# A change to a kernel

A Trainium2 kernel in Tile. Each change is traced through the code before it is run; then its result is given, and at the end why.

## The inputs

From the reference program:

~~~python
D_MODEL = 1024
BATCH = 1
SEQ = 256
DEPTH = 1
PLE_DIM = 256
CONV_WIDTH = D_MODEL // 2
CONV_HEADS = 8
CONV_K = 3
SGU_WIDTH = D_MODEL // 2
SGU_HEADS = 8
SGU_HEAD_DIM = SGU_WIDTH // SGU_HEADS
CHUNK = 128
MIX_WIDTH = CONV_WIDTH + SGU_WIDTH
IN_PROJ_WIDTH = 3 * CONV_WIDTH + 2 * SGU_WIDTH
N_GROUPS = 4
EXPERTS_PER_GROUP = 8
TOP_K_INNER = 2
D_EXPERT = D_MODEL // 2
EPS = 1e-6
CHUNK_2 = 64
CONV_DIM = D_MODEL // 2
CONV_WIDTH_2 = 31
N_HEADS = 8
HEAD_DIM = 64
ATT_DIM = N_HEADS * HEAD_DIM
QBLOCK = 128
D_FF = ((8 * D_MODEL + 3 * 256 - 1) // (3 * 256)) * 256
IN_COLS = 2 * CONV_DIM + 3 * ATT_DIM + 2 * D_MODEL
_drawn_inputs = setup_inputs
def setup_inputs(seed=0):
    out = dict(first_inputs(seed))
    for name, value in second_inputs(seed + 1).items():
        if name != "x":
            out[name + "_2"] = value
    return out
def setup_inputs(seed=0):
    import zlib
    import numpy as np
    out = dict(_drawn_inputs(seed))
    spreads = {}
    factors = {'b_group': 2.791,
     'b_router': 3.754,
     'g_ple': 6.17,
     'conv_ln_b_2': 5.093,
     'b_conv_branch_2': 2.992}
    for name, (base, spread) in spreads.items():
        noise = np.random.default_rng([zlib.crc32(name.encode()), seed]).standard_normal(out[name].shape)
        drawn = base * np.exp(spread * noise) if base else spread * noise
        out[name] = __import__('jax').numpy.asarray(drawn.astype(out[name].dtype))
    for name, factor in factors.items():
        out[name] = (out[name] * factor).astype(out[name].dtype)
    return out
~~~

## The kernel

This version passes the check below. Parts that the changes do not touch are left out, as marked.

~~~python
from contextlib import ExitStack
import concourse.bass as bass
import concourse.tile as tile
from concourse import mybir
from concourse._compat import with_exitstack
F32 = mybir.dt.float32
F32R = mybir.dt.float32r
BF = mybir.dt.bfloat16
I32 = mybir.dt.int32
U32 = mybir.dt.uint32
AF = mybir.ActivationFunctionType
OP = mybir.AluOpType
AX = mybir.AxisListType
# ... lines 14 to 24 stand in the diff
WARM2 = 36
# ... lines 26 to 38 stand in the diff
TAPS = 2
AHEAD = 7
WIDE = ((4, 6, 9, 12, 15), (4, 6, 7, 10, 14, 15, 20, 21, 25, 26))
SOON = 2
F4 = (1, 2, 0, 1)
PLE_AUTO = (0,)
# ... lines 45 to 55 stand in the diff
PK = {}
_n = 0
for _name, _w in (("g_mix", 8), ("w_conv", 12), ("g_sgu", 4), ("dw", 124), ("dw_b", 4), ("ln_g", 4), ("ln_b", 4),
                  ("mix_pre", 8), ("ffn_pre", 8), ("g_ple", 8), ("g_ffn", 8), ("g_fin", 8), ("wr", 288)):
    PK[_name] = _n
    _n += _w
NPK = _n
# ... lines 63 to 72 stand in the diff
        self.nc = nc
        self.raw_pools = [p for p, n in raw_pools]
        self.room = [n for p, n in raw_pools]
        self.parts, self.bufs, self.grown = [part_pool], UNIT_BUFS, 0
        self.chunks, self.units, self.later, self.owed = [], [], [], []
        self.loaded = self.split = self.taken = self.done = 0
        self.room_aside, self.limit = {}, None
    def add(self, src, a, b, cuts, pool=0, gain=None, aside=None, apart=False):
        c = Chunk(src, a, b, pool, gain)
        c.aside, c.apart = aside, not self.chunks or apart
        for cut in cuts:
# ... lines 84 to 89 stand in the diff
        self.units.append(u)
    def load(self, n=1000):
        while n and self.loaded < len(self.chunks):
            c = self.chunks[self.loaded]
# ... lines 94 to 102 stand in the diff
                self.room[c.pool] -= 1
                self.fetch(c, self.raw_pools[c.pool].tile([128, 2048], F32, name="raw"))
            n -= 1
# ... lines 106 to 111 stand in the diff
        elif len(c.src.shape) == 4:
            t = t.rearrange("p (a s b) -> p a s b", a=c.a, s=c.src.shape[2])
            for s in range(c.src.shape[2]):
                self.nc.sync.dma_start(t[:, :, s, :], c.src[:, :, s, :])
        else:
            self.nc.sync.dma_start(raw, c.src)
        for u in c.units:
            u.raw = raw[:, u.a0:u.a0 + u.na, u.b0:u.b0 + u.nb]
    def spare(self, name, tiles):
        self.room_aside[name] = tiles
        self.load()
    def free(self, c):
        if not c.aside:
            self.room[c.pool] += 1
        self.load()
    def grow(self, pool):
        self.parts.append(pool)
        self.grown, self.first = self.split, self.taken
    def split_to(self, n):
        nc = self.nc
        while self.split < min(n, self.limit or len(self.units)):
            u = self.units[self.split]
            p = self.parts[0]
            if len(self.parts) > 1 and (self.split - self.grown) // UNIT_BUFS % 2 == 0:
# ... lines 136 to 142 stand in the diff
                u.hi = hi[:, 0:n_].rearrange("p (a b) -> p a b", a=u.na)
                u.lo = lo[:, 0:n_].rearrange("p (a b) -> p a b", a=u.na)
                if c.gain is None:
                    nc.scalar.copy(u.hi, u.raw)
                    nc.vector.tensor_tensor(u.lo, u.raw, u.hi.bitcast(F32), OP.subtract)
                else:
                    for k in range(u.na):
                        g = c.gain(u.a0 + k)
# ... lines 151 to 157 stand in the diff
            self.free(c)
        self.owed = []
        self.split_to(self.done + self.bufs)
        self.flush()
    def get(self, hold=False):
        if not hold:
            self.done = self.taken
        if len(self.parts) > 1 and self.taken - self.first >= GROW_AT:
            self.bufs = min(self.bufs + 1, 2 * UNIT_BUFS)
# ... lines 167 to 175 stand in the diff
            f()
    def defer(self, f):
        self.later.append(f)
@with_exitstack
def block_kernel(ctx: ExitStack, tc: tile.TileContext, x, pT, pk, rows, brow, wsT, bsp, w_in, w_out,
                 w_gate, w_up, w_down, w_ple_gate, w_ple_proj, w_in_2, w_cb, w_ab, w_out_2,
                 w_ffn_up, w_ffn_down, out, dbg=None):
    nc = tc.nc
    consts = ctx.enter_context(tc.tile_pool(name="consts", bufs=1))
    rawa = ctx.enter_context(tc.tile_pool(name="rawa", bufs=RAW_A))
    partp = ctx.enter_context(tc.tile_pool(name="partp", bufs=UNIT_BUFS))
    small = ctx.enter_context(tc.tile_pool(name="small", bufs=4))
    mp = ctx.enter_context(tc.tile_pool(name="mp", bufs=1))
    moe = ExitStack()
    xp = ctx.enter_context(tc.tile_pool(name="xp", bufs=1))
    rawb = moe.enter_context(tc.tile_pool(name="rawb", bufs=RAW_B))
    ex = moe.enter_context(tc.tile_pool(name="ex", bufs=1))
# ... lines 193 to 196 left out
    def rows_of(w, k0, nk, c0, n):
        return w[k0 * 128:(k0 + nk) * 128, c0:c0 + n].rearrange("(k p) f -> p k f", p=128)
    def gain(name, k0):
        return lambda a: pc(name, k0 + a)
    gm4 = consts.tile([128, 8], F32, name="gm4")
    ws = Stream(nc, [(rawa, RAW_A), (rawb, RAW_B)], partp)
    ring = [RING]
    def add(src, a, b, cuts, gain=None, late=False, apart=False):
        pool, aside = 0, ASIDES.get(len(ws.chunks))
        if not late and not aside:
            pool = 0 if ring[0] % (RAW_A + RAW_B) < RAW_A else 1
            ring[0] += 1
        return ws.add(src, a, b, cuts, pool, gain, aside, apart)
    halves2 = [(0, 2, 0, 512), (2, 2, 0, 512)]
    full2 = [(0, 1, 0, 1024), (1, 1, 0, 1024)]
    for c0 in (2048, 1536, 512, 1024, 0):
        for k0 in (0, 4):
# ... lines 214 to 244 stand in the diff
            src = w2[:, k0:k0 + 4, :, a, :] if c0 is None else rows_of(w_in_2, k0, 4, c0, 512)
            add(src, 4, 512, halves2, late=True)
    for w in (w_ab, w_cb):
        for c0 in (0, 512):
            add(rows_of(w, 0, 4, c0, 512), 4, 512, halves2, late=True)
    for k0 in (0, 2, 4, 6):
        add(rows_of(w_out_2, k0, 2, 0, 1024), 2, 1024, full2, late=True)
# ... lines 252 to 258 left out
    xt = [consts.tile([128, 1024], F32, name=f"x{t}") for t in range(2)]
# ... lines 260 to 265 left out
    jp = consts.tile([128, 128], F32, name="jp")
    nc.gpsimd.iota(jp, pattern=[[1, 128]], base=0, channel_multiplier=-1, allow_small_or_imprecise_dtypes=True)
    mhalf = consts.tile([128, 8], F32, name="mhalf")
    nc.vector.memset(mhalf, -0.5)
    ident = consts.tile([128, 128], F32, name="ident")
    nc.vector.tensor_scalar(ident, jp, 0.0, None, op0=OP.is_equal)
    ident_bf = consts.tile([128, 128], BF, name="ident_bf")
# ... lines 273 to 282 left out
    def square(ss, src, on_vector=False):
# ... lines 284 to 306 left out
    def across(ps, ds):
        for t in range(2):
            nc.tensor.matmul(ps[:, t * 128:(t + 1) * 128], nones, ds[t], start=True, stop=True, skip_group_check=True)
        rb = mp.tile([128, 256], F32, name="rb", tag="rb")
# ... lines 311 to 314 left out
    def four(ap, n=4):
        return ap.rearrange("p (i t) -> p i t", i=n)
# ... lines 317 to 322 left out
    def flip(t, h, ps, hi, lo, src=None, gain=None):
# ... lines 324 to 335 left out
        return [blocks(mp.tile([128, 2, 8, 128], F32R, name=n, tag=n)) for n in ("hi", "lo")]
    def split(hi, lo, src):
        nc.scalar.copy(hi, src)
        nc.vector.tensor_tensor(lo, src, hi.bitcast(F32), OP.subtract)
# ... lines 340 to 348 left out
    def tokens(ps, hi, lo, u, k0, first, last, ts=(0, 1), cs=None):
# ... lines 350 to 357 left out
    def passes(items, at={}, auto=(0, 1, 2, 3)):
# ... lines 359 to 370 left out
    def columns(ps, hi, lo, k0s, first, last, at={}, auto=(0, 1, 2, 3)):
# ... lines 372 to 393 left out
        t = mp.tile([128, 1024], F32, name="gain", tag="gain")
        nc.sync.dma_start(t, row(i))
        return t
    def half_of(c):
        return slice(512 * c, 512 * c + 512)
    cr = mp.tile([128, 2, NE + 1], F32, name="cr")
    comb = cr[:, :, 0:NE]
    R2 = [cr[:, t, NE:NE + 1] for t in range(2)]
    rp = xp.tile([128, 2, NE], F32, name="rp")
# ... lines 403 to 411 stand in the diff
        sa_ = xp.tile([128, 2048], F32, name="xga", tag="xga")
        S0, S1 = sa_[:, 0:1024], sa_[:, 1024:2048]
        S2, S3 = [xp.tile([128, 1024], F32, name=tag, tag=tag) for tag in ("xgb0", "xgb1")]
        def tp():
            return psa.tile([128, 512], F32, name="tp", tag="tp", bufs=2)
        def banks(*tags):
            return [psa.tile([128, 512], F32, name="bank", tag=tag) for tag in tags]
        warm(tp(), WARM)
        hi, lo = parts()
# ... lines 421 to 431 left out
        RB = {}
# ... lines 433 to 438 left out
        gfb = gain_row(0)
# ... lines 440 to 442 left out
        def v_post(t):
            nc.scalar.activation(gv[:, t, :], pv[t], AF.Gelu_apprx_tanh, scale=RA[t])
            st = small.tile([128, 6], F32, name="st")
# ... lines 446 to 453 left out
        def spread():
            rb = across(tp(), RB["d"])
            rb2 = ap_.tile([128, 256], F32, name="rb2")
            nc.vector.tensor_mul(rb2, rb, rb)
            RB[1], RB[2] = rb, rb2
        passes(by_rows([[b] for b in pv], hi, lo, (0, 2, 4, 6), True, True),
               {(0, 2): second, (0, 3): lambda: ws.defer(lambda: v_post(0))})
# ... lines 461 to 470 stand in the diff
        for n in range(1, 4):
            over_n = small.tile([128, 1], F32, name="over")
            nc.vector.tensor_scalar(over_n, p1, 32.0 * n, -32.0, op0=OP.is_gt, op1=OP.mult)
            nc.vector.tensor_add(sid1, sid1, over_n)
        i32 = ap_.tile([128, NE], F32, name="i32")
        nc.vector.tensor_scalar(i32, iota1[:, 0:NE], -1.0, None, op0=OP.add)
        wr = ap_.tile([128, 8, 36], F32, name="wr")
        nc.vector.tensor_tensor(wr, pc("wr", 0, 288).rearrange("p (k e) -> p k e", k=8),
                                pc("g_ffn", 0, 8)[:, :, None].to_broadcast([128, 8, 36]), OP.mult)
# ... lines 480 to 490 left out
        gu, csb, z = four(S3), four(S2), four(S1)
# ... lines 492 to 496 left out
        nc.gpsimd.affine_select(wst, wst, pattern=[[0, 8], [1, 128]], compare_op=OP.is_ge, fill=0.0, base=0,
                                channel_multiplier=-1)
# ... lines 499 to 509 left out
        ysgu = [blocks(ex.tile([128, 2, 4, 128], F32R, name=n)) for n in ("p0", "p1")]
# ... lines 511 to 534 left out
        yc = four(S2)
        yconv = []
        def b_post():
            for n in range(2):
                nc.vector.tensor_mul(yc[:, 2 * n:2 * n + 2], cv[:, 2 * n:2 * n + 2], four(pb[n], 2))
            yb = xp.tile([128, 2, 2, 4, 128], F32R, name="yconv", tag="xga")
# ... lines 541 to 546 stand in the diff
            cs = half_of(c)
            nc.vector.tensor_add(xt[t][:, cs], xt[t][:, cs], po[t][c])
# ... lines 549 to 570 stand in the diff
                     for t in range(2)]
                for t in range(2):
                    f(t, o[t])
                return o
            for t in range(2):
                nc.vector.scalar_tensor_tensor(l40[t][:, 0:36], lgt[t][:, 0:36], R2[t], brt, op0=OP.mult, op1=OP.add)
# ... lines 577 to 585 left out
            eoh = each("eoh", [2, NE], lambda t, o: nc.vector.tensor_tensor(
                o, i32[:, None, :].to_broadcast([128, 2, NE]), ei[t][:, 0:2, None].to_broadcast([128, 2, NE]),
                OP.is_equal))
            for t in range(2):
                nc.vector.tensor_add(mask[:, t, :], eoh[t][:, 0, :], eoh[t][:, 1, :])
            return top, et, eoh
# ... lines 592 to 599 stand in the diff
        for i in range(4):
            us.append(ws.get(hold=i > 0))
            tokens(po, *yconv, us[i], i, False, i == 3, (0,))
        at = {(0, 1): lambda: flip_x1(0, 0), (0, 2): lambda: flip_x1(0, 1), (0, 3): lambda: logits(0, 0),
# ... lines 604 to 607 left out
        for c in range(2):
            for i in range(4):
                tokens(po, *yconv, us[i], i, False, i == 3, (1,), (c,))
                if c and i < EARLY:
                    ws.done += 1
                    ws.advance()
                if (c, i) in at:
                    at[c, i]()
# ... lines 616 to 623 stand in the diff
        ws.spare("xga", in_xga)
        flip_x1(1, 1, True)
        nc.scalar.activation(ap_.tile([128, 1], F32, name="exp"), ident[:, 0:1], AF.Exp)
        rsqrt_sum(SS[1], R2[1])
        gained(1)
# ... lines 629 to 635 stand in the diff
        nc.tensor.matmul(rk[:, 1, 0:NE], ones_bf, mask[:, 0, :], start=True, stop=False)
        nc.tensor.matmul(rk[:, 1, 0:NE], before_bf, mask[:, 1, :], start=False, stop=True)
        nc.tensor.matmul(rk[:, 2, 0:NE], ones_bf, mask[:, 0, :], start=True, stop=False)
        nc.tensor.matmul(rk[:, 2, 0:NE], ones_bf, mask[:, 1, :], start=False, stop=True)
        warm(wb, WARM3)
# ... lines 641 to 655 stand in the diff
            nc.vector.tensor_scalar(gs[:, 0:4], l40[t][:, 32:36], top[t][:, 0:1], None, op0=OP.subtract)
            nc.vector.tensor_tensor(gs[:, 5:6], et[t][:, 1:2], et[t][:, 0:1], OP.subtract)
            picks[t] = eoh[t], gs
        ws.advance()
        dump("x1", xt[0])
        dump("comb", comb)
        dump("rp", rp)
    psm = ctx.enter_context(tc.tile_pool(name="psm", bufs=1, space=PSUM))
# ... lines 664 to 679 stand in the diff
        nc.scalar.activation(gs[:, 5:6], gs[:, 5:6], AF.Exp)
    def weigh(t):
        eoh, gs = picks[t]
        nc.vector.scalar_tensor_tensor(gs[:, 6:7], gs[:, 5:6], 1.0, gs[:, 4:5], op0=OP.add, op1=OP.mult)
        nc.vector.reciprocal(gs[:, 6:7], gs[:, 6:7])
        nc.vector.tensor_tensor(gs[:, 7:8], gs[:, 6:7], gs[:, 5:6], OP.mult)
# ... lines 686 to 792 stand in the diff
            wt = ex.tile([128, 1024], F32, name="wt", tag="p0")
            dg = []
            for t in range(2):
                dg.append(small.tile([128, 128], F32, name="diag", bufs=2))
                nc.vector.tensor_scalar(dg[t], ident, R2[t], None, op0=OP.mult)
# ... lines 798 to 807 stand in the diff
            with tc.For_i(0, NE, 1) as i:
                with tc.If(nc.values_load(counts[0:1, 0:1], min_val=0, max_val=256) > SLOTS):
                    hid = [wk.tile([128, 2, 256], F32, name="ofh", tag=tag, bufs=1) for tag in ("asb", "bsb")]
                    for f in range(4):
                        ps = psm.tile([128, 2, 256], F32, name="ofa", tag="A")
# ... lines 813 to 823 left out
                    for c in range(4):
                        cs = slice(256 * c, 256 * c + 256)
                        nc.gpsimd.dma_start(w4, w_down[bass.ds(i, 1), :, cs].rearrange("o (k p) f -> p (o k) f", p=128))
                        for t in range(2):
# ... lines 828 to 831 left out
                            nc.vector.scalar_tensor_tensor(xt[t][:, cs], ps[:, 0:256], left[:, t, 0:1], xt[t][:, cs],
                                                           op0=OP.mult, op1=OP.add)
                for a, nxt in ((left, nxt), (counts, nxt[0:1, 0, :].bitcast(I32))):
                    nc.vector.tensor_copy(nxt[..., 1:NE], a[..., 1:NE])
                    nc.vector.tensor_copy(a[..., 0:NE - 1], nxt[..., 1:NE])
    PL = {}
# ... lines 838 to 952 stand in the diff
    add_y(1)
    pg = [[psm.tile([128, 512], F32, name="pg", tag=tag) for tag in tags] for tags in (("B", "y00"), ("y10", "P"))]
    R3 = {}
    def norms3():
        for t in range(2):
            R3[t] = rsqrt_sum(mean_sq(xt[t]))
# ... lines 959 to 1005 left out
    def bank(i):
        return psm.tile([128, 512], F32, name="bank", tag=("X", "A", "y00", "y10", "y01", "y11", "B", "P")[i])
# ... lines 1008 to 1034 left out
    def unit():
        u = ws.get()
        conv_some(CONV_N[at_unit[0]] if at_unit[0] < len(CONV_N) else 0)
        for f in steps.get(at_unit[0], ()):
            f()
        at_unit[0] += 1
        return u
    def group2(i):
        ps = bank2(i)
# ... lines 1044 to 1093 left out
        ps = group2(b)
# ... lines 1095 to 1142 left out
    def att_v(g):
        for i in range(2):
            pt = Z[g][i][1][:, 256:512]
            for odd in range(2):
# ... lines 1147 to 1149 left out
                hs = slice(h * 64, h * 64 + 64)
                nc.tensor.matmul(o, vt[0][:, hs], e[:, 0:2, i, :], start=True, stop=False, skip_group_check=True)
                nc.tensor.matmul(o[:, 128:256], vt[1][:, hs], e[:, 2, i, :], start=False, stop=True,
                                 skip_group_check=True)
# ... lines 1154 to 1158 left out
    for g, at in enumerate(ATT_AT):
# ... lines 1160 to 1168 left out
        ps = bank2(n % 2)
# ... lines 1170 to 1191 left out
        for n, src in enumerate((b3[0], b3[1], bias)):
# ... lines 1193 to 1274 left out
    def post_half(t, c, ps, gain, scale=True):
# ... lines 1276 to 1280 left out
    def post(t, pre=None, emit=None, late=None):
        ss, d = PD[t]
        if pre is None:
            r = rsqrt_sum(ss)
        else:
            q = small.tile([128, 2], F32, name="q")
            nc.vector.tensor_scalar(q[:, 0:1], ss[:, 0:1], ss[:, 1:2], pre[1], op0=OP.add, op1=OP.mult)
            nc.vector.tensor_scalar(q[:, 1:2], q[:, 0:1], EPS, None, op0=OP.add)
            r = small.tile([128, 1], F32, name="rstd")
            power(r, q[:, 1:2])
            if late:
                late()
            nc.vector.tensor_mul(r, r, pre[0])
        for c in range(2):
            cs = half_of(c)
            nc.vector.scalar_tensor_tensor(xt[t][:, cs], d[:, cs], r, xt[t][:, cs], op0=OP.mult, op1=OP.add)
            if emit:
                emit(c)
# ... lines 1299 to 1318 left out
    hi, lo = mhi, mlo
    fq = ctx.enter_context(tc.tile_pool(name="fq", bufs=2))
    pj = {jt: bank(b) for jt, b in (((0, 0), 4), ((1, 0), 5), ((0, 1), 6), ((1, 1), 7))}
# ... lines 1322 to 1331 left out
        ps = pj[j, t][:, 0:256].rearrange("p (i n) -> p i n", i=2)
# ... lines 1333 to 1343 left out
    py = [bank2(t) for t in range(2)]
    def down2(j):
        return [a.rearrange("p k (t f) -> p k t f", t=2) for a in HF[j]]
    for j in range(2, 12):
        if j < 11:
            ps = bank2(2 + j % 2)
            for i in range(4):
# ... lines 1351 to 1353 left out
                if j == 2 and i == 2:
                    rb = across(bank(7), ds)
# ... lines 1356 to 1379 left out
def layout(inputs):
# ... lines 1381 to 1386 left out
    def col(v):
        return v.reshape(-1, 128).T
    wr = np.concatenate([a["w_router"].transpose(1, 0, 2).reshape(1024, 32), a["w_group"]], axis=1)
    wr = wr.reshape(8, 128, 36).transpose(1, 0, 2).reshape(128, 288)
# ... lines 1391 to 1407 left out
def kernel(**inputs):
# ... lines 1409 to 1413 left out
    for name, a in layout(inputs).items():
        arrays[f"in_{name}_dram"] = a
        args.append(nc.dram_tensor(f"in_{name}_dram", a.shape, mybir.dt.from_np(a.dtype), kind="ExternalInput").ap())
    args.append(nc.dram_tensor("out_0_dram", (256, 1024), F32, kind="ExternalOutput").ap())
# ... lines 1418 to 1421 left out
~~~

## The check

Each version is built for the chip and then run in the instruction-level simulator with its race detector on. The run must end, and the outputs must be finite and agree with the reference within bounds. A version can fail by a data race, a semaphore race, a deadlock, NaN or inf, wrong values, a read of memory that it has not written, or a refusal by the build. The simulator fills memory that was never written with NaN and refuses most reads of bytes that still belong to an earlier tile. Tile gives a tile its slot at its first write; tiles of one tag take their slots in the order in which the code first writes them, while other ready work may be reordered; a deadlock over slots is found when the kernel is built. The race detector takes semaphore waits and drains, with what follows from them, as order. Queue order serves between TensorE's matmuls and transposes, except in the row-tile case below; on another engine it does not order a compute instruction's write after an earlier compute instruction's read, whatever the distance. It also counts as data races, when nothing orders them, two engines on one PSUM bank and 32-partition quadrant, reads included; two matmuls from different row tiles of one tiling mode into one bank and quadrant; and two Pool instructions in which different Q7 cores both read or both write the same 16 partitions, the cores being counted from each operand's start partition. A wait on an engine's compute instruction covers its earlier compute instructions. Most reads of SBUF or PSUM bytes last written under another tensor's name are refused, padding included.

## Change 1, to the kernel above

~~~diff
--- before.py
+++ after.py
@@ -14,11 +14,12 @@
 PSUM = bass.MemoryType.PSUM
 EPS = 1e-6
 NE = 32
-NP = 16
+NQ = 8
+PER = 4
 SLOTS = 32
 RAW_A = 4
 RAW_B = 8
-RING = 11
+RING = 4
 GROW_AT = 0
 UNIT_BUFS = 4
 WARM = 40
@@ -26,13 +27,10 @@
 WARM3 = 16
 WARM4 = 10
 WARM5 = 20
-APART = (0, (15, 1, 1))
 EARLY = 2
-NATIVE = ()
-DOWN_NATIVE = (1, 0, 1, 0)
-E0 = (2, 5, 4, 6)
-BEYOND_AT = 9
-ASIDES = {25: "p", 27: "xga"}
+BEYOND_AT = 4
+PROJ_AT = 6
+ASIDES = {22: "lo", 24: "p", 28: "part0", 29: "part1", 30: "part2", 31: "part3", 32: "xga"}
 CONV_N = (0, 0, 0, 0, 0, 0, 0, 5, 5, 3, 0, 5, 6, 4, 9, 4, 5, 6, 6, 0, 7, 3, 2, 4, 8, 6, 1, 10, 4, 6, 14, 6, 5, 6, 3, 8)
 PLE_AT = ((0, 3), (1, 0), (1, 2))
 GLU_AT = (4, 4)
@@ -45,11 +43,7 @@
 F5 = (1, 2)
 OUT_AUTO = ()
 CBN = 4
-LAST_ORDER = "gdpud"
 XT_AT = (5, 13)
-LAST_HID = (4, 0)
-PLE_TAGS = "XBXA"
-LAST_NATIVE = (1, 0, 0, 1)
 ATT_AT = ((14, 14, 14, 14, 18, 18, 22), (25, 25, 26, 27, 30, 30, 31))
 SIGMOIDS_AT = (28, 33)
 LN_AT = (32, 33, 34)
@@ -63,10 +57,10 @@
 class Chunk:
     def __init__(self, src, a, b, pool, gain):
         self.src, self.a, self.b, self.pool, self.gain = src, a, b, pool, gain
-        self.units, self.aside = [], None
+        self.units, self.aside, self.whole, self.rows = [], None, False, []
 class Unit:
-    def __init__(self, chunk, a0, na, b0, nb, native=False):
-        self.chunk, self.a0, self.na, self.b0, self.nb, self.native = chunk, a0, na, b0, nb, native
+    def __init__(self, chunk, a0, na, b0, nb):
+        self.chunk, self.a0, self.na, self.b0, self.nb = chunk, a0, na, b0, nb
         self.hi = self.lo = self.raw = None
 class Stream:
     def __init__(self, nc, raw_pools, part_pool):
@@ -84,6 +78,11 @@
             self.unit(c, cut)
         self.chunks.append(c)
         return c
+    def add_whole(self, src, n, pool=0, aside=None):
+        c = Chunk(src, n, 2048 // n, pool, None)
+        c.aside, c.whole = aside, True
+        self.unit(c, (0, n, 0, 2048 // n))
+        self.chunks.append(c)
     def unit(self, c, cut):
         u = Unit(c, *cut)
         c.units.append(u)
@@ -94,9 +93,12 @@
             if c.aside:
                 if c.aside not in self.room_aside:
                     return
-                for u, t in zip(c.units, self.room_aside[c.aside]()):
-                    u.raw = t.rearrange("p (a b) -> p a b", a=u.na)
-                    self.nc.sync.dma_start(u.raw, c.src[:, u.a0:u.a0 + u.na])
+                col = 0
+                for t in self.room_aside[c.aside]():
+                    w = t.shape[-1]
+                    self.nc.sync.dma_start(t, c.src[:, col:col + w])
+                    c.rows.extend(t[:, i:i + c.b] for i in range(0, w, c.b))
+                    col += w
             elif not self.room[c.pool]:
                 return
             else:
@@ -106,6 +108,10 @@
             self.loaded += 1
     def fetch(self, c, t):
         raw = t.rearrange("p (a b) -> p a b", a=c.a)
+        if c.whole:
+            self.nc.sync.dma_start(raw if len(c.src.shape) == 3 else t, c.src)
+            c.rows = [t[:, i:i + c.b] for i in range(0, 2048, c.b)]
+            return
         if c.apart:
             for u in c.units:
                 self.nc.sync.dma_start(raw[:, u.a0:u.a0 + u.na], c.src[:, u.a0:u.a0 + u.na])
@@ -136,7 +142,7 @@
                 p = self.parts[1]
             self.split += 1
             c = u.chunk
-            if not u.native:
+            if not c.whole:
                 n_ = u.na * u.nb
                 hi = p.tile([128, 1024], F32R, name="whi")
                 lo = p.tile([128, 1024], F32R, name="wlo")
@@ -151,7 +157,7 @@
                         nc.scalar.activation(u.hi[:, k], u.raw[:, k], AF.Identity, scale=g)
                         nc.vector.scalar_tensor_tensor(u.lo[:, k], u.raw[:, k], g, u.hi[:, k].bitcast(F32),
                                                        op0=OP.mult, op1=OP.subtract)
-                if u is c.units[-1] and not any(v.native for v in c.units):
+                if u is c.units[-1]:
                     self.free(c)
     def advance(self):
         for c in self.owed:
@@ -167,9 +173,16 @@
         self.advance()
         u = self.units[self.taken]
         self.taken += 1
-        if u is u.chunk.units[-1] and any(v.native for v in u.chunk.units):
-            self.owed.append(u.chunk)
         return u
+    def take(self, n):
+        for c in self.owed:
+            self.free(c)
+        self.owed = [u.chunk for u in self.units[self.taken:self.taken + n]]
+        self.taken += n
+        self.done = self.taken
+        self.split_to(self.done)
+        self.flush()
+        return [c.rows for c in self.owed]
     def flush(self):
         later, self.later = self.later, []
         for f in later:
@@ -214,31 +227,31 @@
             add(rows_of(w_in, k0, 4, c0, 512), 4, 512, halves2, gain("g_mix", k0))
     for k0 in (4, 6, 0, 2):
         add(rows_of(w_out, k0, 2, 0, 1024), 2, 1024, full2)
-    native = [(0, 2, 0, 512), (2, 2, 0, 512, True)]
-    def into(w, q):
-        for e in (2 * q, 2 * q + 1):
-            for k0 in (0, 4):
-                add(rows_of(w[e], k0, 4, 0, 512), 4, 512, native if len(ws.chunks) in NATIVE else halves2)
-    def down(q, c):
-        for e in (2 * q, 2 * q + 1):
-            add(rows_of(w_down[e], 0, 4, 512 * c, 512), 4, 512, native if (DOWN_NATIVE, LAST_NATIVE)[q == NP - 1][2 * c + e % 2] else halves2,
-                apart=(q, c, e % 2) in APART)
-    halves_of = {}
-    for q in range(NP):
-        last_pair = q == NP - 1
-        for step in LAST_ORDER if last_pair else "gdud" if q else "gu":
-            if step in "gu":
-                into((w_gate, w_up)[step == "u"], q)
-            elif step == "p":
-                add(rows_of(w_ple_proj, 0, 2, 0, 1024), 2, 1024, [(0, 2, 256 * i, 256) for i in range(4)])
-            else:
-                down(q - 1, halves_of.get(q, 0))
-                halves_of[q] = 1
-    down(NP - 1, 0)
-    down(NP - 1, 1)
+    def whole(src, n):
+        aside = ASIDES.get(len(ws.chunks))
+        if not aside:
+            pool = 0 if ring[0] % (RAW_A + RAW_B) < RAW_A else 1
+            ring[0] += 1
+        ws.add_whole(src, n, 0 if aside else pool, aside)
+    def rows_in(w, e, n):
+        return w[e].rearrange("(p k) f -> p (k f)", k=n)
+    for q in range(NQ):
+        es = range(PER * q, PER * q + PER)
+        if q == PROJ_AT:
+            whole(rows_of(w_ple_proj, 0, 2, 0, 1024), 2)
+        for w in (w_gate, w_up):
+            for s in range(2):
+                for e in es:
+                    whole(rows_in(w, e, 8)[:, 2048 * s:2048 * s + 2048], 4)
+        for s in range(2):
+            for e in es:
+                if q < NQ - 1:
+                    whole(rows_in(w_down, e, 4)[:, 2048 * s:2048 * s + 2048], 2)
+                else:
+                    whole(w_down[e].rearrange("(p k) f -> p k f", k=4)[:, :, 512 * s:512 * s + 512], 4)
     ws.limit = len(ws.units)
     for k0 in (0, 2, 4, 6):
-        add(rows_of(w_ple_gate, k0, 2, 0, 1024), 2, 1024, full2, gain("g_ple", k0), late=True, apart=k0 in APART)
+        add(rows_of(w_ple_gate, k0, 2, 0, 1024), 2, 1024, full2, gain("g_ple", k0), late=True)
     w2 = w_in_2[:, 0:1024].rearrange("(k p) (s a f) -> p k s a f", p=128, s=2, a=2)
     for c0, a in ((2048, 0), (None, 0), (1024, 0), (1536, 0), (None, 1), (2560, 0), (3072, 0), (3584, 0), (4096, 0)):
         for k0 in (0, 4):
@@ -403,9 +416,8 @@
     rp_bf = xp.tile([128, 2, NE], BF, name="rp_bf")
     most = mp.tile([1, 1], I32, name="most")
     counts = xp.tile([1, NE], I32, name="counts")
-    iota1 = xp.tile([128, 2 * SLOTS], F32, name="iota1")
+    iota1 = xp.tile([128, SLOTS], F32, name="iota1")
     sid1 = mp.tile([128, 1], F32, name="sid1")
-    pair = xp.tile([128, 64], F32, name="pair")
     with ExitStack() as pa:
         ap_ = pa.enter_context(tc.tile_pool(name="ap", bufs=1))
         psa = pa.enter_context(tc.tile_pool(name="psa", bufs=1, space=PSUM))
@@ -461,10 +473,7 @@
         ws.defer(lambda: v_post(1))
         before_bf = ap_.tile([128, 128], BF, name="before_bf")
         nc.vector.tensor_scalar(before_bf, jp, 0.0, None, op0=OP.is_gt)
-        for n in range(2):
-            nc.vector.scalar_tensor_tensor(pair[:, 32 * n:32 * n + 32], jp[:, 64 * n:64 * n + 32], -32.0,
-                                           ident[:, 64 * n:64 * n + 32], op0=OP.is_equal, op1=OP.add)
-        nc.gpsimd.iota(iota1, pattern=[[0, 2], [1, SLOTS]], base=1, channel_multiplier=0, allow_small_or_imprecise_dtypes=True)
+        nc.gpsimd.iota(iota1, pattern=[[1, SLOTS]], base=1, channel_multiplier=0, allow_small_or_imprecise_dtypes=True)
         p1 = small.tile([128, 1], F32, name="p1")
         nc.gpsimd.iota(p1, pattern=[[0, 1]], base=1, channel_multiplier=1, allow_small_or_imprecise_dtypes=True)
         nc.vector.tensor_copy(sid1, p1)
@@ -541,6 +550,7 @@
             yconv.extend(blocks(yb[:, n]) for n in range(2))
             split(*yconv, yc.rearrange("p k (t f) -> p k t f", t=2))
         ws.defer(b_post)
+        ws.spare("lo", lambda: [mp.tile([128, 2048], F32, name="aside", tag="lo")])
         po = [banks("q2", "q3"), banks("m0", "m1")]
         SS, TMP = {}, []
         def add_x1(t, c):
@@ -549,22 +559,20 @@
         def flip_x1(t, c, on_vector=False):
             ps = tp()
             flip_mm(xt[t], c, ps)
-            nc.scalar.copy(TMP[1][:, 4 * c:4 * c + 4, :], four(ps))
+            nc.scalar.copy(TMP[0][:, 4 * c:4 * c + 4, :], four(ps))
             if c == 0:
                 SS[t] = small.tile([128, 2], F32, name="ss")
             square(SS[t][:, c:c + 1], xt[t][:, half_of(c)], on_vector)
         def gained(t):
-            nc.vector.tensor_mul(TMP[0], xt[t], gfb)
-        def split_h2(t):
-            split(hh[0][:, t, :], hh[1][:, t, :], TMP[0])
-        hh = [mp.tile([128, 2, 1024], F32R, name=n, tag=n) for n in ("hi", "lo")]
+            nc.vector.tensor_mul(hh[:, t, :], xt[t], gfb)
+        hh = mp.tile([128, 2, 1024], F32, name="hh", tag="hi")
         mask = ap_.tile([128, 2, NE], BF, name="mask")
         lgt, picks = {}, {}
         def logits(t, c):
             if c == 0:
                 lgt[t] = banks(("q0", "q1")[t])[0]
             for k in range(4 * c, 4 * c + 4):
-                nc.tensor.matmul(lgt[t][:, 0:36], TMP[1][:, k, :], wr[:, k, :], start=(k == 0), stop=(k == 7))
+                nc.tensor.matmul(lgt[t][:, 0:36], TMP[0][:, k, :], wr[:, k, :], start=(k == 0), stop=(k == 7))
         def choose():
             def each(name, shape, f, dtype=F32):
                 o = [(xp if name == "eoh" else ap_).tile([128, *shape], dtype, name=f"{name}{t}")
@@ -592,8 +600,7 @@
         for i in range(4):
             tokens(po, *ysgu, ws.get(), i, i == 0, False)
             if i == 0:
-                tmp = [xp.tile([128, 1024], F32, name="tmp", tag=f"xgb{n}") for n in range(2)]
-                TMP.extend((tmp[0], tmp[1].rearrange("p (k t) -> p k t", k=8)))
+                TMP.append(xp.tile([128, 8, 128], F32, name="tmp", tag="xgb1"))
             if i == 3:
                 ws.spare("p", lambda: [ex.tile([128, 1024], F32, name="aside", tag=f"p{n}") for n in range(2)])
         us = []
@@ -616,8 +623,9 @@
             add_x1(1, c)
             if c == 0:
                 rsqrt_sum(SS[0], R2[0])
-                split_h2(0)
         ws.done = ws.taken
+        for n in range(UNIT_BUFS):
+            ws.spare(f"part{n}", lambda: [partp.tile([128, 1024], F32, name="aside", tag=tag) for tag in ("whi", "wlo")])
         def in_xga():
             t = xp.tile([128, 2048], F32, name="aside", tag="xga")
             return t[:, 0:1024], t[:, 1024:2048]
@@ -629,7 +637,6 @@
         logits(1, 1)
         wb = banks("m1")[0]
         warm(wb, WARM2)
-        nc.scalar.copy(hh[0][:, 1, :], TMP[0])
         top, et, eoh = choose()
         rk = four(banks("m0")[0])
         nc.tensor.matmul(rk[:, 0, 0:NE], before_bf, mask[:, 0, :], start=True, stop=True)
@@ -641,15 +648,14 @@
         nc.vector.scalar_tensor_tensor(rp, rk[:, 0:2, 0:NE], 1.0, mask, op0=OP.add, op1=OP.mult)
         SG = {}
         def onehot(q):
-            SG[q] = mp.tile([128, 2, 2, 2 * SLOTS], F32R, name="S", tag="S", bufs=2)
+            SG[q] = mp.tile([128, 2, PER, SLOTS], F32, name="S", tag="S", bufs=2)
             nc.vector.tensor_tensor(
-                SG[q], iota1[:, None, None, :].to_broadcast([128, 2, 2, 2 * SLOTS]),
-                rp[:, :, 2 * q:2 * q + 2, None].to_broadcast([128, 2, 2, 2 * SLOTS]), OP.is_equal)
+                SG[q], iota1[:, None, None, :].to_broadcast([128, 2, PER, SLOTS]),
+                rp[:, :, PER * q:PER * q + PER, None].to_broadcast([128, 2, PER, SLOTS]), OP.is_equal)
         onehot(0)
         mostf = ap_.tile([128, 1], F32, name="mostf")
         nc.vector.tensor_reduce(mostf, rk[:, 2, 0:NE], AX.X, OP.max)
         nc.vector.tensor_copy(counts, rk[0:1, 2, 0:NE])
-        nc.vector.tensor_tensor(hh[1][:, 1, :], TMP[0], hh[0][:, 1, :].bitcast(F32), OP.subtract)
         nc.vector.tensor_copy(most, mostf[0:1, :])
         for t in range(2):
             gs = xp.tile([128, 8], F32, name=f"gs{t}")
@@ -664,16 +670,20 @@
     wk = moe.enter_context(tc.tile_pool(name="wk", bufs=1))
     Y = [[psm.tile([128, 512], F32, name=f"y{t}{c}", tag=f"y{t}{c}") for c in range(2)] for t in range(2)]
     XG, SH, ST, HS, P = {}, {}, {}, {}, {}
+    def bank_of(tag):
+        return psm.tile([128, 512], F32, name=tag, tag=tag)
+    def quarter(n):
+        return slice(SLOTS * n, SLOTS * n + SLOTS)
     def shares(q):
-        ps = psm.tile([128, 512], F32, name="sp", tag="X")
-        o = ps[:, 0:2]
-        for n in range(2):
-            e, d = 2 * q + n, 64 * n
+        o = bank_of("A")[:, 0:2]
+        for n in range(PER):
+            e = PER * q + n
             for t in range(2):
-                nc.tensor.matmul(o[d:d + 64], SG[q][:, t, n, :].bitcast(F32), cr[:, t, e:NE + 1:NE - e],
+                nc.tensor.matmul(o[quarter(n)], SG[q][:, t, n, :], cr[:, t, e:NE + 1:NE - e],
                                  start=(t == 0), stop=(t == 1), skip_group_check=True)
-        SH[q] = wk.tile([128, 2], F32, name="sh", bufs=3)
-        ws.defer(lambda: nc.vector.tensor_copy(SH[q], o))
+        SH[q] = wk.tile([128, 3], F32, name="sh", bufs=2)
+        nc.vector.tensor_copy(SH[q][:, 0:2], o)
+        nc.vector.tensor_tensor(SH[q][:, 2:3], SH[q][:, 0:1], SH[q][:, 1:2], OP.mult)
     def exps(t):
         gs = picks[t][1]
         nc.scalar.activation(gs[:, 0:4], gs[:, 0:4], AF.Exp, accum_out=gs[:, 4:5])
@@ -686,107 +696,81 @@
         nc.vector.tensor_scalar(comb[:, t, :], eoh[:, 0, :], gs[:, 6:7], None, op0=OP.mult)
         nc.vector.scalar_tensor_tensor(comb[:, t, :], eoh[:, 1, :], gs[:, 7:8], comb[:, t, :],
                                        op0=OP.mult, op1=OP.add)
-    GA = {}
-    def room(pool, n, tag):
-        t = pool.tile([128, n, 6 * SLOTS], F32R, name="room", tag=tag)
-        nc.gpsimd.tensor_scalar(t[:, :, 2 * SLOTS:4 * SLOTS], ident[:, None, 0:64].to_broadcast([128, n, 64]), 0.0, None,
-                                op0=OP.mult)
-        return t
-    def both(t):
-        return t.rearrange("p k (e c) -> p k e c", e=3)[:, :, 0:3:2, :]
-    def alone(t, k, n):
-        return t[:, k, 2 * SLOTS * n:2 * SLOTS * (n + 2)]
-    def gather(q, i, tag, js=(0, 1)):
-        if 0 in js:
-            if i == 0:
-                XG[q] = XG[q - 2] if q >= 2 else room(xp, 8, f"xgb{1 - q}")
-            GA[i] = psm.tile([128, 512], F32, name="ga", tag=tag)
-        bank = GA[i]
-        ps = bank[:, 0:256].rearrange("p (k e j s) -> p k e j s", k=2, e=2, j=2)
-        for j in js:
+    def gather(q, tags):
+        XG[q] = xp.tile([128, 8, PER * SLOTS], F32, name="xg", tag=f"xgb{q % 2}")
+        per = 8 // len(tags)
+        banks = [bank_of(tag)[:, 0:128 * per] for tag in tags]
+        for t in range(2):
+            for k in range(8):
+                nc.tensor.matmul(banks[k // per][:, k % per * 128:k % per * 128 + 128], hh[:, t, k:1024:8],
+                                 SG[q][:, t].rearrange("p e s -> p (e s)"), start=(t == 0 and k % per == 0),
+                                 stop=(t == 1), skip_group_check=True)
+        for i, ps in enumerate(banks):
+            o = XG[q][:, per * i:per * i + per].rearrange("p k s -> p (k s)")
+            if i % 2:
+                nc.vector.tensor_copy(o, ps)
+            else:
+                nc.scalar.copy(o, ps)
+    def stripes(ps, lhs, rows, k, w, first, last):
+        for n in range(PER):
+            nc.tensor.matmul(ps[quarter(n)], lhs[:, quarter(n)], rows[n][k][:, w], start=first, stop=last,
+                             skip_group_check=True)
+    def into(q, tag, at={}):
+        ps = bank_of(tag)
+        for s in range(2):
+            rows = ws.take(PER)
+            for k in range(4):
+                stripes(ps, XG[q][:, 4 * s + k], rows, k, slice(0, 512), s == 0 and k == 0, s == 1 and k == 3)
+                if 4 * s + k in at:
+                    at[4 * s + k]()
+        return ps
+    def to_slots(q):
+        ps = bank_of("A")
+        for n in range(PER):
+            for t in range(2):
+                nc.tensor.matmul(ps[quarter(n), t * 128:(t + 1) * 128],
+                                 rp_bf[:, t, PER * q + n:PER * q + n + 1].to_broadcast([128, SLOTS]), ident_bf,
+                                 start=(t == 0), stop=(t == 1), skip_group_check=True)
+        ST[q] = wk.tile([128, 256], F32, name="st", bufs=2)
+        nc.vector.tensor_scalar(ST[q], ps[:, 0:256], sid1, None, op0=OP.is_equal)
+    def out_of(q, c, tag):
+        p = P[q, c] = ex.tile([128, 512], F32, name="P", tag=f"p{c}")
+        if c:
+            nc.vector.tensor_copy(p, P[tag])
+        else:
+            nc.scalar.copy(p, P[tag])
+    def down(q, tags):
+        for c in range(2):
+            P[tags[c]] = bank_of(tags[c])
+        for s in range(2):
+            rows = ws.take(PER)
             for k in range(2):
-                for t in range(2):
-                    nc.tensor.matmul(ps[:, k, :, j], hh[j][:, t, (2 * i + k) * 128:(2 * i + k + 1) * 128],
-                                     SG[q][:, t, :, 0:SLOTS], start=(j == 0 and k == 0 and t == 0), stop=(t == 1),
-                                     skip_group_check=True)
-        if 1 not in js:
-            return
-        o, ps = both(XG[q][:, 2 * i:2 * i + 2]), bank[:, 0:256].rearrange("p (k e c) -> p k e c", k=2, e=2)
-        if q == 0:
-            nc.scalar.copy(o, ps)
-        elif i % 2:
-            ws.defer(lambda: nc.vector.tensor_copy(o, ps))
-        else:
-            ws.defer(lambda: nc.scalar.copy(o, ps))
-    def slot_mm(ps, lhs, u, k, first, last):
-        f, l = first and k == 0, last and k == u.na - 1
-        if u.native:
-            nc.tensor.matmul(ps, lhs.bitcast(F32), u.raw[:, k, :], start=f, stop=l, skip_group_check=True)
-        else:
-            nc.tensor.matmul(ps, lhs, u.hi[:, k, :], start=f, stop=False, skip_group_check=True)
-            nc.tensor.matmul(ps, lhs, u.lo[:, k, :], start=False, stop=l, skip_group_check=True)
-    def into(ps, q, at={}):
-        for n in range(2):
-            for i in range(4):
-                u = ws.get()
-                for k in range(2):
-                    slot_mm(ps, alone(XG[q], 2 * i + k, n), u, k, n == 0 and i == 0, n == 1 and i == 3)
-                if 4 * n + i in at:
-                    at[4 * n + i]()
-    def evict(q, ps, tag):
-        o = wk.tile([128, 512], F32, name=tag, tag=tag, bufs=1)
-        ws.defer(lambda: nc.scalar.activation(o, ps, AF.Copy, scale=SH[q][:, 1:2]))
-        return o
-    def to_slots(q):
-        ps = psm.tile([128, 512], F32, name="rb", tag="A")
-        for n in range(2):
-            for t in range(2):
-                nc.tensor.matmul(ps[64 * n:64 * n + 64, t * 128:(t + 1) * 128],
-                                 rp_bf[:, t, 2 * q + n:2 * q + n + 1].to_broadcast([128, 64]), ident_bf,
-                                 start=True, stop=True, skip_group_check=True)
-        ST[q] = (mp.tile([128, 256], F32R, name="S", tag="S", bufs=2) if q == NP - 1 else
-                 wk.tile([128, 256], F32R, name="st", bufs=1))
-        ws.defer(lambda: nc.vector.tensor_scalar(ST[q], ps[:, 0:256], sid1, None, op0=OP.is_equal))
-    def half(q, c, tag="P", ns=(0, 1), now=False):
-        if ns[0] == 0:
-            P[q, c, "ps"] = psm.tile([128, 512], F32, name="P", tag=tag)
-        ps = P[q, c, "ps"]
-        for n in ns:
-            for i in range(2):
-                u = ws.get()
-                for k in range(2):
-                    slot_mm(ps, alone(HS[q], 2 * i + k, n), u, k, n == 0 and i == 0, n == 1 and i == 1)
-        if ns[-1] == 0:
-            return
-        p = P[q, c] = ex.tile([128, 2, 512], F32R, name="P", tag=f"p{c}")
-        def post():
-            nc.scalar.activation(p[:, 0], ps, AF.Identity, scale=SH[q][:, 0:1])
-            nc.vector.scalar_tensor_tensor(p[:, 1], ps, SH[q][:, 0:1], p[:, 0].bitcast(F32),
-                                           op0=OP.mult, op1=OP.subtract)
-        post() if now else ws.defer(post)
+                for c in range(2):
+                    stripes(P[tags[c]], HS[q][:, 2 * s + k], rows, k, half_of(c), s == 0 and k == 0, s == 1 and k == 1)
+        for c in range(2):
+            out_of(q, c, tags[c])
+    def down_half(q, c, tag):
+        P[tag] = bank_of(tag)
+        rows = ws.take(PER)
+        for k in range(4):
+            stripes(P[tag], HS[q][:, k], rows, k, slice(0, 512), k == 0, k == 3)
+        out_of(q, c, tag)
     def scatter(q, c):
         for t in range(2):
-            for n in range(2):
-                nc.tensor.matmul(Y[t][c], ST[q][:, t * 128:(t + 1) * 128], P[q, c][:, n], start=(q == 0 and n == 0),
-                                 stop=(q == NP - 1 and n == 1), skip_group_check=True)
-    def hidden(q, asb, bsb):
-        ps = psm.tile([128, 2, 4, 64], F32, name="T", tag="X")
-        for j, s in enumerate((asb, bsb)):
-            for f in range(4):
-                nc.tensor.matmul(ps[:, j, f, :], s[:, f * 128:(f + 1) * 128], pair, start=True, stop=True,
-                                 skip_group_check=True)
-        sa = mp.tile([128, 256], F32, name="rb", tag="rb").rearrange("p (f s) -> p f s", f=4)
-        if q == NP - 1:
-            HS[q] = XG[q - 1][:, 4:8]
-        else:
-            HS[q] = HS[q - 1] if q else room(wk, 4, "hs")
-        h, (a, b) = sa.rearrange("p f (n s) -> p f n s", n=2), [both(HS[q])[..., 32 * i:32 * i + 32] for i in range(2)]
-        def post():
-            nc.scalar.activation(sa, ps[:, 0], AF.Silu)
-            nc.vector.tensor_mul(sa, sa, ps[:, 1])
-            nc.scalar.copy(a, h)
-            nc.vector.tensor_tensor(b, h, a.bitcast(F32), OP.subtract)
-        ws.defer(post)
+            nc.tensor.matmul(Y[t][c], ST[q][:, t * 128:(t + 1) * 128], P[q, c], start=(q == 0), stop=(q == NQ - 1),
+                             skip_group_check=True)
+    def gated(q, a, b):
+        sa = wk.tile([128, 512], F32, name="asb", tag="asb")
+        nc.scalar.activation(sa, a, AF.Silu, scale=SH[q][:, 1:2])
+        h = wk.tile([128, 512], F32, name="bsb", tag="bsb")
+        nc.vector.scalar_tensor_tensor(h, b, SH[q][:, 2:3], sa, op0=OP.mult, op1=OP.mult)
+        return h
+    def hidden(q, h):
+        ps = bank_of("X")
+        for k in range(4):
+            nc.tensor.transpose(ps[:, k * 128:k * 128 + 128], h[:, k:512:4], ident)
+        HS[q] = wk.tile([128, 4, 128], F32, name="hs")
+        nc.scalar.copy(HS[q].rearrange("p k s -> p (k s)"), ps)
     def beyond():
         with tc.If(nc.values_load(most, min_val=0, max_val=256) > SLOTS):
             hT = xp.tile([128, 8, 256], F32, name="hT", tag="xga")
@@ -798,10 +782,8 @@
             for k in range(8):
                 ps = psm.tile([128, 512], F32, name="oft", tag="X")
                 for t in range(2):
-                    for j in range(2):
-                        nc.tensor.matmul(ps[:, t * 128:(t + 1) * 128],
-                                         hh[j][:, t, k * 128:(k + 1) * 128].bitcast(F32), dg[t],
-                                         start=(j == 0), stop=(j == 1), skip_group_check=True)
+                    nc.tensor.matmul(ps[:, t * 128:(t + 1) * 128], hh[:, t, k * 128:(k + 1) * 128], dg[t],
+                                     start=(t == 0), stop=(t == 1), skip_group_check=True)
                 nc.vector.tensor_copy(hT[:, k, :], ps[:, 0:256])
             left, nxt = [wk.tile([128, 2, NE], F32, name=name, bufs=1) for name in ("left", "nxt")]
             nc.vector.scalar_tensor_tensor(left, rp, float(SLOTS), comb, op0=OP.is_gt, op1=OP.mult)
@@ -838,115 +820,66 @@
     def load_p():
         PL["t"] = mp.tile([128, 1024], F32, name="gain", tag="gain")[:, 0:512].rearrange("p (k t) -> p k t", k=2)
         nc.sync.dma_start(PL["t"], pT)
-    def split_p():
+    def ple_proj():
         PL["v"] = xp.tile([128, 2, 1024], F32, name="ppv", tag="xga")
-        PL["p"] = [a.rearrange("p (k t) -> p k t", k=2) for a in
-                   (XG[NP - 2].rearrange("p k c -> p (k c)")[:, 0:512], mp.tile([128, 512], F32R, name="S", tag="S", bufs=2))]
-        ws.defer(lambda: split(*PL["p"], PL["t"]))
-    def ple_proj(i, tag):
-        ps = psm.tile([128, 2, 256], F32, name="pj", tag=tag)
-        u = ws.get()
-        phi, plo = PL["p"]
-        for k in range(2):
-            for t in range(2):
-                for n, (a, b) in enumerate(((phi, u.hi), (phi, u.lo), (plo, u.hi))):
-                    nc.tensor.matmul(ps[:, t, :], a[:, k, t * 128:(t + 1) * 128], b[:, k, :],
-                                     start=(k == 0 and t == 0 and n == 0), stop=(k == 1 and n == 2),
-                                     skip_group_check=True)
-        ws.defer(lambda: nc.scalar.copy(PL["v"][:, :, 256 * i:256 * i + 256], ps))
+        rows = ws.take(1)[0]
+        for t in range(2):
+            for c in range(2):
+                ps = bank_of("PX"[c])
+                for k in range(2):
+                    nc.tensor.matmul(ps, PL["t"][:, k, t * 128:(t + 1) * 128], rows[k][:, half_of(c)],
+                                     start=(k == 0), stop=(k == 1), skip_group_check=True)
+                if c:
+                    nc.vector.tensor_copy(PL["v"][:, t, half_of(c)], ps)
+                else:
+                    nc.scalar.copy(PL["v"][:, t, half_of(c)], ps)
     exps(0)
     exps(1)
-    for j in range(2):
-        for i in range(4):
-            gather(0, i, "ABPX"[i], (j,))
+    gather(0, "ABPX")
     weigh(0)
     weigh(1)
     nc.vector.tensor_copy(rp_bf, rp)
     onehot(1)
-    def last_steps():
-        q, c, sb = NP - 1, 0, {}
-        for n, step in enumerate(LAST_ORDER):
-            if step == "p":
-                for i in range(4):
-                    ple_proj(i, PLE_TAGS[i])
-            elif step in "gu":
-                tag = "AB"[step == "u"]
-                ps = psm.tile([128, 512], F32, name=tag, tag=tag)
-                into(ps, q, {2: (lambda: scatter(q - 2, 1)) if n == 0 or LAST_ORDER[0:n] == "p" else (lambda: None),
-                             5: (lambda: to_slots(q - 1)) if step == "u" else (lambda: None)})
-                sb[step] = evict(q, ps, "asb" if step == "g" else "bsb")
-            else:
-                half(q - 1, c, ns=(0,))
-                if LAST_HID == (n, 0):
-                    hidden(q, sb["g"], sb["u"])
-                half(q - 1, c, ns=(1,))
-                if c:
-                    scatter(q - 1, 0)
-                c = 1
-            if LAST_HID == (n, 1):
-                hidden(q, sb["g"], sb["u"])
-    for q in range(NP):
-        last = q == NP - 1
-        def early():
-            shares(0)
-        def ahead(i, tag):
-            if not last:
-                gather(q + 1, i, tag)
-        def mid():
-            if q >= 2:
-                scatter(q - 2, 1)
-            if not last:
-                shares(q + 1)
-            if q == NP - 5:
+    shares(0)
+    for q in range(NQ):
+        last = q == NQ - 1
+        if q == PROJ_AT:
+            ple_proj()
+        a = into(q, "A", {5: lambda: [q and scatter(q - 1, c) for c in range(2)]})
+        b = into(q, "B")
+        h = gated(q, a, b)
+        if not last:
+            gather(q + 1, "PX")
+        to_slots(q)
+        hidden(q, h)
+        if not last:
+            shares(q + 1)
+            if q + 2 < NQ:
+                onehot(q + 2)
+            if q + 1 == PROJ_AT:
                 load_p()
-        if last:
-            last_steps()
-            break
-        pA = psm.tile([128, 512], F32, name="A", tag="A")
-        into(pA, q, {**({E0[0]: early} if q == 0 else {}), E0[1] if q == 0 else 2: mid, E0[2]: lambda: ahead(0, "B"),
-                     E0[3]: lambda: ahead(1, "B" if q == 0 else "X")})
-        asb = evict(q, pA, "asb")
-        if q:
-            half(q - 1, 0)
-        ahead(2, "X")
-        pB = psm.tile([128, 512], F32, name="B", tag="B")
-        into(pB, q, {2: lambda: ahead(3, "A"), 5: lambda: q and to_slots(q - 1)})
-        bsb = evict(q, pB, "bsb")
-        if q + 2 < NP:
-            onehot(q + 2)
-        if q:
-            half(q - 1, 1, ns=(0,))
-            half(q - 1, 1, ns=(1,))
-            scatter(q - 1, 0)
-        if q == 0:
-            ws.flush()
-        hidden(q, asb, bsb)
-        if q == NP - 2:
-            ws.defer(split_p)
-        if q == BEYOND_AT:
-            ws.flush()
-            beyond()
-    to_slots(NP - 1)
-    half(NP - 1, 0, "B")
-    scatter(NP - 2, 1)
+            if q == BEYOND_AT:
+                beyond()
+            down(q, "PB")
+    q = NQ - 1
+    down_half(q, 0, "P")
     def add_y(c):
         for t in range(2):
             nc.vector.tensor_add(xt[t][:, half_of(c)], xt[t][:, half_of(c)], Y[t][c])
     def flip2(c, tags):
         for t in range(2):
             flip(t, c, psm.tile([128, 512], F32, name="fl", tag=tags[t]), hi, lo)
-    half(NP - 1, 1, "P", ns=(0,))
-    scatter(NP - 1, 0)
+    scatter(q, 0)
     add_y(0)
+    down_half(q, 1, "B")
     ws.limit += SOON
-    half(NP - 1, 1, "P", ns=(1,), now=True)
-    ws.flush()
+    ws.advance()
     g_fin = gain_row(1)
     hi, lo = parts()
     flip2(0, ("X", "A"))
     ws.limit = None
     ws.advance()
-    scatter(NP - 1, 1)
+    scatter(q, 1)
     moe.close()
     xparts = ctx.enter_context(tc.tile_pool(name="xparts", bufs=UNIT_BUFS))
     ws.grow(xparts)
~~~

### Trace

1. Hunks in order.
 - Constants: NP=16 becomes NQ=8, PER=4; RING=4; new ASIDES.
 - Chunk/Unit/Stream: `native` goes; `add_whole`, `rows` and `take(n)` come; whole units are never split.
 - Weight order: per q, gate, up and down, 4 experts × 2 halves of 2048 columns; proj before q=6.
 - iota1 shrinks to 32 columns; `pair` goes.
 - Asides: mp "lo", partp whi/wlo ×4. TMP is one tile (xgb1); hh is one F32 tile (mp "hi"); onehot is [128,2,4,32] F32.
 - Expert functions are rewritten in F32 over banks A, B, P, X, y00..y11, with output stripes at partitions 0/32/64/96.
 - `beyond` reads the single hh; ple_proj takes raw rows.
 - The main loop and the tail are rewritten.

2. Chunk numbering. w_in gives 5×2=10 chunks and w_out 4, so q=0 gate is 14..21, up 22..29, down 30..37. ASIDES 22, 24, 28–31 and 32 all have 2-D sources from `rows_in`, so `c.src[:, col:col + w]` is legal. Chunk 24 (b=512) gives two rows per 1024-wide tile; chunks 30–32 (b=1024) give one. Each ends with the 4 or 2 rows the stripes index.

3. Are rows loaded when `take` returns them? An empty list would fail at `rows[n][k]`. With RING=4, chunks 0–7 are pool 1, 8–11 pool 0, 12–19 pool 1, then 20, 21, 23, 25 pool 0, and 26, 27, 33–38 pool 1. Everything through 32 loads once w_in and w_out are split and the asides are spared.
 - Take 1 is 14–17. Take 2 (18–21) frees four of pool 1, loading 33–36.
 - Take 3 (22–25) frees 18–21: 37, 38, then 39, 40 in pool 0.
 - Take 4 (26–29) frees 23, 25: 41, 42. Take 5 (30–33) frees 26, 27: 43, 44.
 - Take 6 (34–37) frees 33: 45. Take 7 (38–41) frees 34–37: 46–49. Take 8 (42–45) finds its four loaded.
 From there twelve slots turn in ring order with four owed, and `take(1)` for proj only shifts the phase.

4. The tail. Whole chunks number 8×16+1=129, so late chunks begin at 143. Non-aside chunks before that: 143−7=136, so the ring ends at 140. Ring 132–135 are pool 0 and 136–139 pool 1. The final take frees the four pool-0 chunks, so the first four late chunks load; `ws.limit += SOON` with `ws.advance()` then splits two units of chunk 143 with `u.raw` set. moe.close comes after the last scatter.

5. Asides over older tiles.
 - "lo": parts' lo is 2×8×128 F32R = 8192 bytes, the same as 2048 F32. The spare follows `ws.defer(b_post)`, whose `pb` must already exist; the w_in passes themselves sit in lines left out. The printed later matmuls read ysgu, yconv and xt.
 - part0–3: spared after `ws.done = ws.taken`, all w_out units having been split and their tokens issued, so four whi and four wlo slots come free. The next whi writer is the SOON split, long after takes 4 and 5.
 - "p" follows the ysgu tokens; P tiles on p0/p1 follow take 3. xga goes aside (take 5), hT at q=4, ppv at q=6. No older reader is issued after a newer writer.

6. hh and TMP. `gained(t)` writes hh[:, t]; gained(1) is printed, while the call for t=0 lies in lines left out, and `split_h2(0)`, which needed its product, shows it existed. logits and flip_x1 agree on TMP[0], [128,8,128]. S3's last reader (`b_post`, which reads cv) precedes TMP's first write, as the deferred `b_post` is flushed by the `ws.get()` of the ysgu tokens.

7. Index order of the contraction. hh uses `k:1024:8`, so XG[:, k] partition p holds dim 8p+k. `rows_in(w, e, 8)` puts row 8p+k at block k, and half s holds blocks 4s..4s+3; `XG[q][:, 4 * s + k]` matches. For down, h[:, k:512:4] transposed gives dim 4p+k, against block 2s+k with b=1024; the last group uses all four k per column half. proj keeps (k p), as does pT's view.

8. Do the start flags lose sums? In gather, start is set at t=0, k%per=0 only, clearing the bank; the other t=0 blocks find clear bits and overwrite, and t=1 adds. Under the Trainium skill's PSUM page, first_mm clears a bank only in the quadrants written, so four stripes in one bank have four independent groups: stripe n starts at its own first k. In to_slots and beyond, t=1 goes to other columns whose bits t=0 cleared, so it overwrites. hidden's transposes accumulate nothing. Y starts at q=0 and adds over 8 groups, with nothing else in its banks.

9. Are stripes at 96 legal? The TensorE page allows column tiles at 0/32/64/96 and reports a 4×4 packing measured. K is 128 throughout, so no two row tiles meet. Operands pair F32 with F32 (XG/rows, SG/cr, ST/P, PL/rows) or bf16 with bf16, and N ≤ 512. Any stricter builder check cannot be seen; this stays a residual risk.

10. Values. `cr[:, t, e:NE + 1:NE - e]` yields columns e and 32 for e=0 (step 32) and e=31 (step 1). SH is (comb, R2, product); h = silu(a·R2)·b·(R2·comb), so P needs no scale. sid1 subtracts 32 for each of p1>32, 64, 96, matching quarters 1..32. rp_bf holds integers up to 256, exact in bf16. `weigh` precedes `shares(0)`, so comb is written.

11. Slots per trip. q=0: gather fills xgb0, SG[0] and SG[1] take both S slots; onehot(2) follows shares(1) and gather(1), and SG[0]'s readers are issued. q=4: scatter(3) runs at k=5, freeing p0 before beyond's wt; HS[4] is separate from asb/bsb, which hidden has finished with. q=7: scatter(6) reads ST[6] while to_slots(7) gets the other slot; P[7,0] follows scatter(6,0). Bank order on A is into, to_slots, shares, into, each evicted by printed reads before the next tile.

12. Space: XG, hs, iota1, S and pair shrink; only st's second buffer grows, by 1 KiB. The eight PSUM tags stay. Unwritten bytes: all four quarters of SH, ST, a, b and P are written, so no reader meets NaN.

13. Weighing. No fault was found in load order, slots, flags or indices. The riskiest new access is the whi/wlo aside DMA over w_out's part tiles, closed by the spare standing after `ws.done = ws.taken`; next is the stripe at partition 96. The forecast is that the version passes.

Verdict before the run: it passes the check (chance of passing: 79 in 100).

### Result

The version passed the check. It also gave the right result on a Trainium2 chip.

## Why change 1 passed

A near version deadlocked:

~~~text
DeadlockException: Deadlock detected!
Tile wt_2392 (needed by I-2390, BassTileConditionalBlock from kernel.py::775) is waiting for a slot of tag 'p0' of pool 'ex' (bufs=1); all of that tag's slots are held by P_2372.
If the tiles on a line above must be live at the same time, raise bufs= for their tag or give some of them another tag.
  line 1351, in kernel: with tile.TileContext(nc) as tc:
~~~

From that version to this one:

~~~diff
--- before.py
+++ after.py
@@ -859,7 +859,7 @@
             if q + 1 == PROJ_AT:
                 load_p()
-            down(q, "PB")
             if q == BEYOND_AT:
                 beyond()
+            down(q, "PB")
     q = NQ - 1
     down_half(q, 0, "P")
~~~

The fragile place is slot `p0` of pool `ex`, which has one buffer. `beyond()` writes `wt` there inside a `tc.If`, and `out_of` puts `P[q, 0]` there. Each `P[q, 0]` is read only by `scatter(q, 0)`, issued for q < 7 where `4 * s + k` is 5 in the next trip's first `into`.

With `BEYOND_AT = 4`, `P[3, 0]` has had its scatter issued at that point of trip 4, so its release needs nothing after `beyond()`. `if q == BEYOND_AT: beyond()` then stands ahead of `down(q, "PB")`, so `wt` takes `p0` first, and `P[4, 0]` is first written after the block.

The near version has only those lines swapped. There `down` wrote `P[4, 0]` first, and its reader `scatter(4, 0)` comes in trip 5, behind the block. The message reports the slot: `wt_2392`, needed by conditional block I-2390, waits for `p0`, "all of that tag's slots are held by P_2372". The message gives no q, but P_2372 is `P[4, 0]`: tiles of one tag are first written in code order, and it is the last on `p0` before `wt`.

The rule comes from the message and Tile's slot allocation: one slot, with the holder's last reader kept behind the waiter by a fixed order, here the written order under `tc.manual_schedule()`. No program is built from that version. This version passed and was also right on the chip.

The trace in hindsight. The forecast was right. Step 11 decided it: "scatter(3) runs at k=5, freeing p0 before beyond's wt". It did not say that `down(4)` must follow `beyond()`, and step 13 put the top risk elsewhere.

Step 4 is false: "8×16+1=129". Each q adds 24 chunks, so 8×24+1=193; late chunks begin at 207, not 143; 200 are non-aside, and the ring ends at 204, not 140. "The final take frees the four pool-0 chunks" is false: it frees ring 196–199, pool 1; ring 192–195 were freed one take earlier. Its conclusion stands.

Step 12 is false about S in "S and pair shrink": S keeps 256 elements, 1024 bytes per partition, and only `pair` goes.

Steps 5 and 6 lean on left-out lines; step 7's claim about pT rests on the version before, which passed with the same `PL["t"]` view against `rows_of(w_ple_proj, 0, 2, 0, 1024)`. The pass settles step 9's builder doubt.

To carry over. When a conditional block borrows a single-buffered tag, check at its position in the loop that the tag's current holder already has its last reader issued, especially where that reader is deferred to the next trip.
